# A change to a kernel

A Trainium2 kernel in raw Bass. Each change is traced through the code before it is run; then its result is given, and at the end why.

## The inputs

From the reference program:

~~~python
D_MODEL = 1024
BATCH = 1
SEQ = 512
DEPTH = 2
N_A = DEPTH // 2
N_B = DEPTH - N_A
RET_HEADS = 4
RET_QK_DIM = D_MODEL // RET_HEADS
RET_V_DIM = 2 * RET_QK_DIM
RET_V_TOTAL = RET_HEADS * RET_V_DIM
RET_CHUNK = 128
A_IN_WIDTH = 2 * D_MODEL + 2 * RET_V_TOTAL
SWA_HEAD_DIM = 64
SWA_Q_HEADS = D_MODEL // SWA_HEAD_DIM
SWA_KV_HEADS = SWA_Q_HEADS // 8
SWA_GROUP = SWA_Q_HEADS // SWA_KV_HEADS
SWA_Q_WIDTH = SWA_Q_HEADS * SWA_HEAD_DIM
KV_WIDTH = SWA_KV_HEADS * SWA_HEAD_DIM
WINDOW = 128
BLOCK = 128
REL_BUCKETS = 32
REL_MAX_DIST = 128
EPS = 1e-6
DEPTH_2 = 1
D_MIX = D_MODEL
MLA_HEADS = 4
MLA_NOPE = 128
MLA_ROPE = 64
MLA_QK = MLA_NOPE + MLA_ROPE
MLA_V = 128
MLA_Q_LORA = 384
MLA_KV_LORA = 256
DIFF_HEADS = 4
DIFF_DQK = 64
DIFF_DV = 2 * DIFF_DQK
IN_MLA = MLA_Q_LORA + MLA_KV_LORA + MLA_ROPE
IN_DIFF_Q = DIFF_HEADS * 2 * DIFF_DQK
IN_DIFF_V = DIFF_HEADS * DIFF_DV
IN_COLS = IN_MLA + 2 * IN_DIFF_Q + IN_DIFF_V
ROPE_THETA = 10000.0
Q_BLOCK = 128
RMS_EPS = 1e-6
def setup_inputs(seed=0):
    out = dict(first_inputs(seed))
    for name, value in second_inputs(seed + 1).items():
        if name != "x":
            out[name + "_2"] = value
    return out
def setup_inputs(seed=0):
    import zlib
    import numpy as np
    out = dict(_drawn_inputs(seed))
    spreads = {}
    factors = {'kv_norm_g': 8.0,
     'k_norm_g': 8.0,
     'b_norm_g': 8.0,
     'b_q_norm_g': 8.0,
     'b_sinks': 6.701,
     'ada_b_2': 4.533,
     'norm1_g_2': 8.0,
     'mla_q_lat_g_2': 22.472,
     'mla_w_q_up_2': 5.953,
     'mla_kv_lat_g_2': 24.598,
     'mla_w_kv_up_2': 3.583,
     'mla_q_g_2': 25.12,
     'mla_k_g_2': 8.0,
     'diff_q_g_2': 64.0,
     'diff_k_g_2': 64.0,
     'diff_lq1_2': 64.0,
     'diff_lk1_2': 64.0,
     'diff_lq2_2': 200.0,
     'diff_lk2_2': 8.0,
     'diff_subln_g_2': 200.0,
     'norm2_g_2': 8.0,
     'peer_w_q_2': 3.006,
     'peer_sub_keys_2': 3.026,
     'peer_u_2': 3.343,
     'peer_v_2': 3.0}
    for name, (base, spread) in spreads.items():
        noise = np.random.default_rng([zlib.crc32(name.encode()), seed]).standard_normal(out[name].shape)
        drawn = base * np.exp(spread * noise) if base else spread * noise
        out[name] = __import__('jax').numpy.asarray(drawn.astype(out[name].dtype))
    for name, factor in factors.items():
        out[name] = (out[name] * factor).astype(out[name].dtype)
    return out
~~~

## The kernel

This version passes the check below. Parts that the changes do not touch are left out, as marked.

~~~python
from collections import namedtuple
from contextlib import ExitStack
import numpy as np
import concourse.bass as bass
from concourse import mybir
F32 = mybir.dt.float32
U32 = mybir.dt.uint32
F32R = mybir.dt.float32r
F16 = mybir.dt.float16
ALU = mybir.AluOpType
ACT = mybir.ActivationFunctionType
AX = mybir.AxisListType
P = 128
T = 512
NT = T // P
D = 1024
KD = D // P
NB = 8
BANK = 512
# ... lines 20 to 32 left out
PEER_H, NKEYS, TOPK = 8, 128, 16
# ... lines 34 to 36 left out
GATHERED = 2
DENSE = NT - GATHERED
DT = DENSE * P
PAIR = 2
STEPS = NKEYS // PAIR
REGIONS = 4
RKEYS = NKEYS // REGIONS
RSTEPS = STEPS // REGIONS
# ... lines 45 to 48 left out
NE = DENSE
HEAD_STEPS = STEPS // PEER_H
# ... lines 51 to 62 left out
PIECE = 1024
NPIECE = 4
NEXPERTS = 8
# ... lines 66 to 135 left out
    for half in range(2):
# ... lines 137 to 166 left out
        for half in range(2) if v >= SWA_OUT and v % 2 else ():
# ... lines 168 to 171 left out
        for half in range(2) if t == 2 else ():
# ... lines 173 to 259 left out
    for n, what, at, heads, width in ((0, "ql", 0, 1, Q_LAT), (1, "kvl", 0, 1, KV_LAT), (1, "kpe", KV_LAT, 1, ROPE),
                                      (2, "dq", 0, 8, ROPE), (3, "dk", 0, 8, ROPE)):
# ... lines 262 to 267 left out
def network(nc, ins, out):
# ... lines 269 to 313 left out
    with ExitStack() as ctx:
# ... lines 315 to 318 left out
        def sem(name):
            return ctx.enter_context(nc.semaphore(name))
        xres = sb("xres", [P, NT, D])
        ring = sb("ring", [P, 3 * NPIECE * PIECE])
# ... lines 323 to 369 left out
        w_hi = [parts(f"w_hi{q}", "ring", (NPIECE + 2 * q) * PIECE, PIECE) for q in range(NPIECE)]
        w_lo = [parts(f"w_lo{q}", "ring", (NPIECE + 2 * q + 1) * PIECE, PIECE) for q in range(NPIECE)]
        x_hi = parts("x_hi", "hT", 0, KD, T)
        x_lo = {"a": parts("x_lo_a", "xres", 0, KD, T), "b": parts("x_lo_b", "work", 4096, KD, T),
# ... lines 374 to 381 left out
        gates = tables[:, 0:2048].rearrange("p (a d) -> p a d", a=2)
# ... lines 383 to 385 left out
        a_x, a_sq = W(8192, NT, D), W(20480, NT, D)
# ... lines 387 to 389 left out
        b_kvT, b_qT, b_xn, b_qn = W(0, KD, T), W(0, KD, T), W(16384, NT, D), W(8192, NT, D)
# ... lines 391 to 396 left out
        c_xn = W(0, NT, D)
# ... lines 398 to 414 left out
        d_xn, d_qT = W(4096, NT, D), W(23552, 4, DT)
        d_s = [W(5120 + g * DT, DENSE, NKEYS) for g in range(PEER_H)] + \
              [W(2048 + g * DT, DENSE, NKEYS) for g in range(PEER_H)]
# ... lines 418 to 427 left out
        late_s = xres[:, :, :].rearrange("p t (f u n) -> p (t f) u n", u=GATHERED, n=NKEYS)
        keys = W(20480, 2 * PEER_H, NKEYS)
        kept = [hT[:, k, 0:GATHERED * P] for k in range(KD)]
        iT, jT = xres[:, 0, 0:P].bitcast(F16), xres[:, 0, P:2 * P].bitcast(F16)
        gT = [xres[:, 0, 2 * P:3 * P].bitcast(F16), xres[:, 0, 3 * P:4 * P].bitcast(F16)]
        by_slot = lambda v: v[:, 0:GATHERED * SLOTS].rearrange("p (h u k) -> p h u k", u=GATHERED, k=TOPK)
        eidx = by_slot(consts[:, NKEYS:NKEYS + GATHERED * SLOTS].bitcast(U32))
        g_late = by_slot(consts[:, NKEYS + GATHERED * SLOTS:NKEYS + 2 * GATHERED * SLOTS])
        r_a, r_coef = by_slot(kept[5]), by_slot(kept[6])
        e_sum = kept[7][:, 0:GATHERED * PEER_H].rearrange("p (h u) -> p h u", u=GATHERED)
        e_inv = kept[7][:, 16:16 + GATHERED * PEER_H].rearrange("p (h u) -> p h u", u=GATHERED)
        r_y = [tables[:, 0:D], hT[:, 0:4, 0:GATHERED * P]]
        LateRanking = namedtuple("LateRanking", "rank eq sums sel")
        def late_places(place):
            def Y(at, *dims):
                n = int(np.prod(dims))
                v = place[:, at:at + n]
                return v.rearrange("p (a b) -> p a b", b=dims[-1]) if len(dims) == 2 else \
                    v.rearrange("p (a b c) -> p a b c", b=dims[1], c=dims[2]) if len(dims) == 3 else v
            n, k = GATHERED, GATHERED * TOPK
            return LateRanking(
                rank=Ranking(
                    scr=Y(0, 2 * n, NKEYS), cand=Y(512, n, SUMS), cscr=Y(784, n, SUMS), eq=None,
                    v=Y(1056, 2, n, TOPK), idxf=Y(1120, 2, n, TOPK), idx=Y(1184, 2, n, TOPK).bitcast(U32),
                    pos=Y(1248, 3, k).bitcast(U32), posf=Y(1344, 2, k), past=Y(1408, k)),
                eq=[Y(0, k, TOPK), Y(512, k, TOPK)], sums=Y(1440, n, TOPK), sel=Y(1472, 2, n, TOPK))
        late = [late_places(W(14336, 2048))] + [late_places(ring[:, 10240:12288])] * (PEER_H - 1)
        d_h2 = tables[:, 2048:4096].rearrange("p (t d) -> p t d", d=D)
        grid = W(0, RSTEPS, RSTEPS, PAIR * BATCH).rearrange("p x y (j t) -> p x y j t", t=BATCH)
        u_ring, v_ring = W(16384, 2, PAIR, KD, P), W(20480, 2, PAIR, D)
        twins = lambda v: v.bitcast(F16).rearrange("p (g n t) -> p g n t", g=BATCH // TWIN, t=TWIN)
        i_cols = consts[:, NKEYS + 2 * GATHERED * SLOTS:NKEYS + 2 * GATHERED * SLOTS + DT]
        wide_iota = consts[:, 0:NKEYS * TWIN // 2].bitcast(F16).rearrange("p (i t) -> p i t", t=TWIN)
        hot_i = [twins(ring[:, 8192 + b * 1024:8192 + (b + 1) * 1024]) for b in range(2)]
        hot_j = [[twins(v) for v in vs] for vs in ((ysum[:, 0:256], ysum[:, 256:512]), (spare[:, 0:256], spare[:, 256:512]))]
        g_rest = spare[:, 0:DT]
        experts = [W(8192 + r * 2 * D, 2 * D) for r in range(4)] + \
                  [ring[:, r * 2 * D:(r + 1) * 2 * D] for r in range(4)] + [ring[:, 8192:10240]]
        def row_place(slot):
            return slot if slot <= NEXPERTS else (slot - 1) % NEXPERTS
        def landings(slot):
            return 1 if slot <= NEXPERTS else (slot - 1) // NEXPERTS + 1
        def place_user_before(slot):
            return slot - (NEXPERTS + 1 if slot <= 2 * NEXPERTS else NEXPERTS)
        first_places = [experts[6], ring[:, 10240:12288]]
        first_u = [v.rearrange("p (j k i) -> p j k i", j=PAIR, k=KD) for v in first_places]
        u_slots = [u_ring[:, s] for s in range(2)]
        act_hot = [twins(v) for v in (experts[7][:, 0:D], experts[7][:, D:2 * D], experts[7][:, 0:D])]
# ... lines 476 to 481 stand in the diff
        piece_loaded = [sem(f"piece_loaded{s}") for s in range(NPIECE)]
        w_high = sem("w_high")
        w_split = sem("w_split")
        w_used = sem("w_used")
        x_high = sem("x_high")
        kvT_even = sem("kvT_even")
        kvT_odd = sem("kvT_odd")
        o_high = sem("o_high")
        x_low = sem("x_low")
        x_again = sem("x_again")
        x_loaded = [sem(f"x_loaded{t}") for t in range(NT)]
        const_loaded = sem("const_loaded")
        ret_loaded = sem("ret_loaded")
        row_loaded = sem("row_loaded")
        gate_bias = sem("gate_bias")
        bias_kept = sem("bias_kept")
        bias_loaded = sem("bias_loaded")
        made = sem("made")
        sq_done = sem("sq_done")
        ms_done = sem("ms_done")
        rr_done = sem("rr_done")
        xn_done = sem("xn_done")
        silu_c = sem("silu_c")
        ada_step = sem("ada_step")
        mod_done = sem("mod_done")
        qk_tmp = sem("qk_tmp")
        qk_done = sem("qk_done")
        z_sq = sem("z_sq")
        z_ms = sem("z_ms")
        z_p = sem("z_p")
        z_r = sem("z_r")
        bias_done = sem("bias_done")
        k_sq = sem("k_sq")
        k_ss = sem("k_ss")
        k_ms = sem("k_ms")
        k_r = sem("k_r")
        k_n = sem("k_n")
        hn_sq = sem("hn_sq")
        hn_ss = sem("hn_ss")
        hn_ms = sem("hn_ms")
        hn_r = sem("hn_r")
        kvl_scaled = sem("kvl_scaled")
        sw_s = sem("sw_s")
        sw_m = sem("sw_m")
        sw_d = sem("sw_d")
        sinks_done = sem("sinks_done")
        sw_e = sem("sw_e")
# ... lines 529 to 539 left out
        at_p = sem("at_p")
        at_rl = sem("at_rl")
        at_w = sem("at_w")
        od_sq = sem("od_sq")
        od_ms = sem("od_ms")
        od_r = sem("od_r")
        od_rr = sem("od_rr")
        od_scaled = sem("od_scaled")
        sub_done = sem("sub_done")
        out_tmp = sem("out_tmp")
        last_gate = sem("last_gate")
        route = sem("route")
        route_e = sem("route_e")
        routed = sem("routed")
        placed = sem("placed")
        pick_step = sem("pick_step")
        picked = sem("picked")
        keys_loaded = sem("keys_loaded")
        x_kept = sem("x_kept")
        late_step = sem("late_step")
        late_placed = sem("late_placed")
        late_exp = sem("late_exp")
        iota_ready = sem("iota_ready")
        gate_part = sem("gate_part")
        u_loaded = [sem(f"u_loaded{b}") for b in range(2)]
        first_u_loaded = [sem(f"first_u_loaded{n}") for n in range(2)]
        v_loaded = [sem(f"v_loaded{b}") for b in range(2)]
        hot_step = sem("hot_step")
        rows_weighted = sem("rows_weighted")
        weights_made = sem("weights_made")
        rows_summed = sem("rows_summed")
        hot_ready = sem("hot_ready")
        spread_summed = sem("spread_summed")
        one_made = sem("one_made")
        i_kept = sem("i_kept")
        squared = sem("squared")
        hot_act = sem("hot_act")
        last_sum = sem("last_sum")
        spread_kept = sem("spread_kept")
        u_done = sem("u_done")
        dense_gelu = sem("dense_gelu")
        dense_coef = sem("dense_coef")
        v_done = sem("v_done")
        g_loaded = [sem(f"g_loaded{r}") for r in range(NEXPERTS + 1)]
        g_used = sem("g_used")
        dotted = sem("dotted")
        gelu_done = sem("gelu_done")
# ... lines 587 to 592 stand in the diff
            eng.wait_ge(bank_full[b], use + 1)
            return ps[:, b, :]
        def taken(ins_, *key):
            ins_.then_inc(bank_free[jobs(*key)[0]], 1)
        def drained(eng, *key):
            b, use = jobs(*key)
            eng.wait_ge(bank_free[b], use + 1)
        def raw(*name):
            c = place[name]
            n = pieces[c].src.shape[1]
            at = c % NPIECE * PIECE
            return ring[:, at:at + n].rearrange("p (k c) -> p k c", k=pieces[c].kt)
        def arrived(eng, *name):
            c = place[name]
            eng.wait_ge(piece_loaded[c % NPIECE], 16 * (c // NPIECE + 1))
        def high_low(*name):
            q = split_at[name]
            n = splits[q].src.shape[1]
            return [v[q % NPIECE][:, 0:n].rearrange("p (k c) -> p k c", k=splits[q].kt) for v in (w_hi, w_lo)]
        def used(eng, piece):
            if piece.last is None:
                eng.wait_ge(w_used, counted[piece.name])
            else:
                full(eng, *piece.last)
        def sqbuf(n):
            return tmp[:, n % 2, :]
        block = ctx.enter_context(nc.Block())
        @block.sync
        def _(sp):
            def load_piece(c):
                at = c % NPIECE * PIECE
                sp.dma_start(ring[:, at:at + pieces[c].src.shape[1]], pieces[c].src).then_inc(piece_loaded[c % NPIECE], 16)
            load_piece(0)
            sp.dma_start(ident[:], ins["ident"]).then_inc(const_loaded, 16)
            for t in range(NT):
                sp.dma_start(a_x[:, t, :], ins["x"][t * P:(t + 1) * P, :]).then_inc(x_loaded[t], 16)
                if t == 0:
                    sp.dma_start(cols[:], ins["cols"]).then_inc(const_loaded, 16)
            for c, piece in enumerate(pieces):
                name = piece.name
                if c == 0:
                    continue
                if name == ("a_in", 1, 0):
                    sp.dma_start(trigA, ins["trig_a"]).then_inc(ret_loaded, 16)
                    sp.dma_start(decay, ins["decay"]).then_inc(ret_loaded, 16)
                if c >= NPIECE:
                    before = pieces[c - NPIECE]
                    if before.kind == "ada":
                        sp.wait_ge(ada_step, KD * before.name[1] + 2 * before.name[2] + 2)
                    elif before.kind == "split":
                        sp.wait_ge(w_split, split_at[before.name] + 1)
                    else:
                        full(sp, *before.last)
                load_piece(c)
                if name == ("pq", 0, 0):
                    full(sp, "mT", KD - 1)
                    sp.dma_start(keys[:], ins["sub_keys"].rearrange("p (a n) -> p a n", n=NKEYS)).then_inc(keys_loaded, 16)
                if name == ("a_out", 1, 0):
                    drained(sp, "ret_s", RET_H - 1, NT - 1)
                    sp.dma_start(gates, ins["gate_b"]).then_inc(gate_bias, 16)
                    full(sp, "a_in", 11, 3)
                    for t in range(NT):
                        sp.dma_start(xres[:, t, :], ins["x"][t * P:(t + 1) * P, :]).then_inc(x_again, 16)
            u_rows = ins["u_steps"].rearrange("n p c -> p n c")
            v_rows = ins["peer_v"].rearrange("(i n) d -> i n d", i=NKEYS)
            def load_u(n, b):
                sp.dma_start(u_ring[:, b, :, :, :].rearrange("p j k i -> p (j k i)").unsqueeze(1),
                             u_rows[:, bass.ds(n, 1), :]).then_inc(u_loaded[b], 16)
            def load_v(n, b):
                sp.dma_start(v_ring[:, b, :, :], v_rows[:, bass.ds(n * PAIR, PAIR), :]).then_inc(v_loaded[b], 16)
            for n in range(2):
                sp.dma_start(first_places[n].unsqueeze(1), u_rows[:, n:n + 1, :]).then_inc(first_u_loaded[n], 16)
            for n in range(2):
                load_u(n + 2, n)
            full(sp, "peer_l", 2 * PEER_H - 1)
            sp.wait_ge(picked, 2 * PEER_H - 1)
            sp.wait_ge(routed, 2)
            for n in range(2):
                load_v(n, n)
            with sp.Fori(1, STEPS // 2 - 1) as turn:
                for b in range(2):
                    n = turn * 2 + b
                    sp.wait_ge(v_done, n - 1)
                    load_v(n, b)
                    sp.wait_ge(u_done, n + 1)
                    load_u(n + 2, b)
# ... lines 679 to 685 stand in the diff
        @block.tensor
        def _(pe):
            opened = [0]
            def start(*key):
                assert jobs.number[key] == opened[0], key
                opened[0] += 1
                b, use = jobs(*key)
                if use:
                    pe.wait_ge(bank_free[b], use)
                return ps[:, b, :]
            def end(mm, *key):
                mm.then_inc(bank_full[jobs(*key)[0]], 1)
            def transposes(key, src, ready=None):
                o = start(*key)
                for t in range(NT):
                    s = src(t)
                    if ready is not None:
                        ready(t)
                    mm = pe.transpose(o[0:s.shape[1], t * P:(t + 1) * P], s, ident[:])
                end(mm, *key)
            def stream_transposes(name, xn, ready):
                def one(k, t):
                    mm = pe.transpose(ps[:, jobs(name, k)[0], t * P:(t + 1) * P], xn[:, t, k * P:(k + 1) * P], ident[:])
                    if t == NT - 1:
                        end(mm, name, k)
                for k in range(KD):
                    start(name, k)
                    for t in range(NT - 1):
                        if k == 0:
                            ready(t)
                        one(k, t)
                ready(NT - 1)
                for k in range(KD):
                    one(k, NT - 1)
            def project(keys_, names, x, tokens, width, tile_major=0, ready=[lambda k: None] * 2, order=range(4),
                        ahead=lambda i: None):
                os = {}
                steps, k = [], 0
                for name in names:
                    steps.append((name, range(k, k + splits[split_at[name]].kt)))
                    k += len(steps[-1][1])
                major = len(steps) - tile_major
                def one(i, name, ks):
                    whi, wlo = high_low(*name)
                    if name == names[0]:
                        os[i] = start(*keys_[i])
                    for a, columns in ((0, (0, 1)), (1, (0,))):
                        for k in ks:
                            if i == 0:
# ... lines 735 to 845 left out
            def swa_scores(v, i):
# ... lines 847 to 853 left out
                for m in range(2):
                    for half in range(2):
                        rows_ = slice(half * SWA_D, (half + 1) * SWA_D)
# ... lines 857 to 941 left out
            for n in range(n_units + ATT_LAG):
                if n < n_units:
                    kind, h, i = att_units[n]
                    q, N = slice(i * P, (i + 1) * P), (i + 1) * P
# ... lines 946 to 954 left out
                    else:
# ... lines 956 to 958 left out
                        for c in range(2):
                            rows_ = slice(c * ROPE, (c + 1) * ROPE)
# ... lines 961 to 970 left out
                for what, hh in TURNED.get(n, ()):
                    at = slice(hh * P, (hh + 1) * P)
# ... lines 973 to 1035 left out
            def key_scores(queries, name, g, buf):
                drained(pe, queries, g)
                o = start(name, g)
                for t in range(DENSE):
# ... lines 1040 to 1042 left out
            ALL, EARLY, LATE = range(KD), slice(GATHERED * P, T), slice(0, GATHERED * P)
# ... lines 1044 to 1063 left out
            def table(i, src):
                o = start("pairs", i)
                for t in range(DENSE):
# ... lines 1067 to 1069 left out
            pe.sem_inc(spread_summed, 2)
# ... lines 1071 to 1079 left out
            def spread_gates(m, s, hot):
# ... lines 1081 to 1086 left out
                mm.then_inc(spread_summed, 1)
# ... lines 1088 to 1095 left out
            def last_dense_v(n, s, load):
                pe.wait_ge(v_loaded[s], load)
                pe.wait_ge(dense_coef, n + 1)
                for t in range(DENSE):
# ... lines 1100 to 1106 left out
            def dense_v(n, s, load, first=False):
                pe.wait_ge(v_loaded[s], load)
                pe.wait_ge(dense_coef, n + 1)
                for j in range(PAIR):
                    for t in range(DENSE):
# ... lines 1112 to 1163 left out
            dense_v(STEPS - 2, STEPS % 2, STEPS // 2 * 16)
            last_dense_v(STEPS - 1, 1 - STEPS % 2, STEPS // 2 * 16)
            def sum_rows(u, weight, row, halves, first=False, last=False):
                for half in halves:
                    at = slice(half * BANK, (half + 1) * BANK)
# ... lines 1169 to 1172 left out
            for u in range(GATHERED):
                pe.wait_ge(g_used, (STEPS - 1) * STEP_ROWS - 2 * GATHERED + u + 1)
# ... lines 1175 to 1180 left out
                for halves in ((0, 1),) if u == 0 else ((0,), (1,)):
                    pe.wait_ge(weights_made, u + 1)
                    sum_rows(u, row_weight[0][u], row_v[0][row_place((STEPS - 1) * STEP_ROWS - GATHERED + u)], halves)
                    pe.wait_ge(weights_made, GATHERED + u + 1)
                    sum_rows(u, row_weight[2][u], row_v[0][row_place((STEPS - 1) * STEP_ROWS + u)], halves, last=True)
        @block.vector
        def _(dve):
            def stream_norm(n, xn, t, turn=None):
                dve.wait_ge(rr_done, NT * n + (t if turn is None else turn) + 1)
                dve.tensor_scalar(xn[:, t, :], xres[:, t, :], stat[:, 2, t:t + 1], None, ALU.mult).then_inc(xn_done, 1)
# ... lines 1191 to 1195 left out
            def add_residual(name, n, xn, gate=None, between=None, ahead_of_last=None):
                for half in range(2):
                    if half == 1 and between is not None:
                        between()
                    for t in range(NT):
# ... lines 1201 to 1205 left out
                        x = xres[:, t, half * BANK:(half + 1) * BANK]
# ... lines 1207 to 1232 left out
            def ada_out(n):
                part, half = ADA_ORDER[n] // 2, ADA_ORDER[n] % 2
                o = full(dve, "ada", n)
                if part in (2, 5):
                    g = gates[:, part // 3, half * BANK:(half + 1) * BANK]
# ... lines 1238 to 1400 left out
            def swa_limits(v):
                g = v % SWA_KV
                m_, d_ = swa_stat(0, v), swa_stat(1, v)
                at = slice(2 * SWA_JOBS * g, 2 * SWA_JOBS * (g + 1))
# ... lines 1405 to 1435 left out
            def swa_low(q, half):
                dve.wait_ge(o_high, RET_K + 2 * q + half + 1)
                at = slice(4 * half, 4 * half + 4), slice(q * P, (q + 1) * P)
# ... lines 1439 to 1557 left out
            def att_norm(n):
                kind, h, i = att_units[n]
                N = (i + 1) * P
                at = slice(n % 16, n % 16 + 1)
# ... lines 1562 to 1581 left out
            def att_out(n):
                kind, h, i = att_units[n]
                at = slice(n % 16, n % 16 + 1)
# ... lines 1585 to 1589 left out
            def att_scale(n):
                kind, h, i = att_units[n]
                at = slice(i * DIFF_H, (i + 1) * DIFF_H)
# ... lines 1593 to 1626 left out
            def add_last(half, t, i):
                o = full(dve, "c_out", half, t)
                x = xres[:, t, half * BANK:(half + 1) * BANK]
                dve.tensor_tensor(tmp[:, i % 2, :], o, gates[:, 0, half * BANK:(half + 1) * BANK],
# ... lines 1631 to 1841 left out
            def one_hot_j(region, m):
                dve.wait_ge(spread_summed, m + 1)
                dve.tensor_tensor(hot_j[m % 2][1], batch_of(jT, m, RKEYS), numbers(region * RKEYS, RKEYS),
                                  ALU.is_equal).then_inc(hot_step, 1)
            def one_hot_i(m):
                dve.tensor_tensor(hot_i[m % 2], batch_of(iT, m, NKEYS), numbers(0, NKEYS), ALU.is_equal)
            def weighted_j(m):
                dve.wait_ge(hot_step, m + 1)
                for part in range(PARTS):
                    last = dve.tensor_tensor(hot_j[m % 2][part], hot_j[m % 2][1], batch_of(gT[part], m, RKEYS), ALU.mult)
                last.then_inc(hot_ready, 1)
            coef_steps = Steps(coef_step)
            def dot_rows(n, pair, tiles=range(GATHERED)):
                h, k = n // HEAD_STEPS, n % HEAD_STEPS * STEP_K + pair
                for u in tiles:
                    slot = n * STEP_ROWS + pair * GATHERED + u
                    e = row_place(slot)
                    dve.wait_ge(g_loaded[e], 16 * landings(slot))
                    dve.tensor_tensor_reduce(out=experts[e][:, 0:D], in0=experts[e][:, 0:D], in1=d_h2[:, u, :],
                                             scale=1.0, scalar=0.0, op0=ALU.mult, op1=ALU.add,
                                             accum_out=r_a[:, h, u, k:k + 1]).then_inc(dotted, 1)
            def row_coefs(n, pairs=(0, STEP_K)):
                h, at = n // HEAD_STEPS, slice(n % HEAD_STEPS * STEP_K + pairs[0], n % HEAD_STEPS * STEP_K + pairs[1])
                if n % HEAD_STEPS == 0 and pairs[0] == 0:
                    dve.wait_ge(late_exp, GATHERED * (h + 1))
                    coef_steps(dve.reciprocal(e_inv[:, h, :], e_sum[:, h, :]))
                    coef_steps.settle()
                    coef_steps(dve.tensor_tensor(g_late[:, h], g_late[:, h],
                                                 e_inv[:, h, :].unsqueeze(2).to_broadcast([P, GATHERED, TOPK]), ALU.mult))
                    coef_steps.settle()
                dve.wait_ge(gelu_done, n + 1 + (n > 0 or pairs[0] > 0) + (n == STEPS - 1 and pairs[0] > 0))
                coef_steps(dve.tensor_tensor(r_coef[:, h, :, at], r_coef[:, h, :, at], g_late[:, h, :, at], ALU.mult))
            def add_rows(n, pair, tiles=range(GATHERED)):
                h, k = n // HEAD_STEPS, n % HEAD_STEPS * STEP_K + pair
                for u in tiles:
                    slot = n * STEP_ROWS + pair * GATHERED + u
                    if slot >= GATHERED:
                        dve.wait_ge(g_used, slot + 1 - GATHERED)
                    dve.scalar_tensor_tensor(r_y[u], row_v[u][row_place(slot)], r_coef[:, h, u, k:k + 1], r_y[u],
                                             ALU.mult, ALU.add).then_inc(g_used, 1)
            def last_sums(u, halves):
                slot = STEPS * STEP_ROWS - GATHERED + u
                for half in halves:
                    dve.wait_ge(rows_summed, 1 if u == 0 else 2 + half)
                    at = slice(half * BANK, (half + 1) * BANK)
                    dve.scalar_tensor_tensor(xres[:, u, at], row_v[0][row_place(slot)][:, at],
                                             r_coef[:, PEER_H - 1, u, TOPK - 1:TOPK], row_ps[u][:, half, :],
                                             ALU.mult, ALU.add).then_inc(last_sum, 1)
            def gathered_out(u, halves):
# ... lines 1891 to 1897 stand in the diff
                dve.tensor_tensor(xres[:, GATHERED + t, :], y, gates[:, 1, :], ALU.mult).then_inc(out_ready, 1)
            def gating(n):
                region = n // RSTEPS
                if n % RSTEPS == 0:
                    dve.wait_ge(spread_kept, (region + 1) * RSTEPS + 2)
                dve.wait_ge(dense_gelu, n + 1)
                gated = tmp[:, n % 2, :].rearrange("p (j b t) -> p j b t", b=RSTEPS, t=BATCH)
                gate = grid[:, n % RSTEPS] if region % 2 == 0 else grid[:, :, n % RSTEPS]
                dve.tensor_tensor(gated, gated, gate.rearrange("p b j t -> p j b t"), ALU.mult).then_inc(dense_coef, 1)
            for m in range(RSTEPS):
                one_hot_j(0, m)
                if m not in ACT_HOT:
                    one_hot_i(m)
                weighted_j(m)
                if m < 4:
                    late_piece(0, 4 + m)
            for i in range(GATHERED * 2):
                drained(dve, "h2", i)
            full(dve, "pqL", 2 * PEER_H - 1)
            dot_rows(0, 0, (0,))
            gating(0)
            dot_rows(0, 0, (1,))
            dve.wait_ge(y_zero, GATHERED)
            row_coefs(0, (0, 1))
            coef_steps.settle()
            add_rows(0, 0)
            dot_rows(0, 1)
            for n in range(STEPS - 1):
                region = n // RSTEPS
                batches = SPREAD_LATER[n] if n < len(SPREAD_LATER) else (n + RSTEPS,)
                if region + 1 < REGIONS:
                    for m in batches[0:1]:
                        one_hot_j(region + 1, m)
                        if m in DVE_HOT:
                            one_hot_i(m)
                elif n < STEPS - 2:
                    gating(n + 1)
                row_coefs(n, (0, STEP_K) if n else (1, 2))
                if region + 1 < REGIONS:
                    for m in batches[0:1]:
                        weighted_j(m)
                    for m in batches[1:2]:
                        one_hot_j(region + 1, m)
                        weighted_j(m)
                coef_steps.settle()
                if n == STEPS - 2:
                    dve.sem_inc(rows_weighted, 1)
                add_rows(n, 0 if n else 1)
                if n == STEPS - 3:
                    gating(STEPS - 1)
                elif n == STEPS - 2:
                    dense_out(0)
                dot_rows(n + 1, 0)
                if n == 0:
                    dve.wait_ge(u_done, 2)
                if n < len(FIRST_PIECES):
                    for piece in FIRST_PIECES[n]:
                        late_piece(1, piece)
                elif (n + 2) // HEAD_STEPS + 1 < PEER_H:
                    for piece in NEXT_PIECES[(n + 2) % HEAD_STEPS]:
                        late_piece((n + 2) // HEAD_STEPS + 1, piece)
                if region + 1 < REGIONS:
                    gating(n + 1)
                if 0 < n < STEPS - 2:
                    add_rows(n, 1)
                if n == STEPS - 2:
                    dense_out(1)
# ... lines 1965 to 1970 stand in the diff
        @block.scalar
        def _(act):
            split_n = [0]
            def high_parts(end):
                while split_n[0] < min(end, len(splits)):
                    q = split_n[0]
                    piece = splits[q]
                    if q >= NPIECE:
                        used(act, splits[q - NPIECE])
                    arrived(act, *piece.name)
                    n = piece.src.shape[1]
                    at = place[piece.name] % NPIECE * PIECE
                    act.activation(w_hi[q % NPIECE][:, 0:n], ring[:, at:at + n], ACT.Copy).then_inc(w_high, 1)
                    split_n[0] += 1
            def high_parts_for(*name):
                high_parts(split_at[name] + NPIECE)
            def stream_squares(n, xn, ready, tiles=range(NT)):
                for t in tiles:
                    ready(t)
                    act.activation(xn[:, t, :], xres[:, t, :], ACT.Square,
                                   accum_out=stat[:, 0, t:t + 1]).then_inc(sq_done, 1)
            act.wait_ge(const_loaded, 32)
            high_parts(1)
            for k in range(KD):
                o = full(act, "xT_a", k)
                act.activation(x_hi[:, k, :], o, ACT.Copy, scale=col("a_g", k)).then_inc(x_high, 1)
                if k % 2:
                    high_parts(min(k // 2 + 2, NPIECE))
            act.dma_start(bias_w, ins["rel_bias"]).then_inc(row_loaded, 16)
            act.dma_start(bias_hot, ins["bias_hot"]).then_inc(row_loaded, 16)
            act.dma_start(bias_mask, ins["bias_mask"]).then_inc(row_loaded, 16)
            act.dma_start(rows[:], ins["rows"]).then_inc(row_loaded, 16)
            act.dma_start(iota[:], ins["iota"]).then_inc(row_loaded, 16)
            act.dma_start(causal, ins["causal"]).then_inc(row_loaded, 16)
            act.dma_start(trig[:], ins["trig"]).then_inc(row_loaded, 16)
            for t in range(NT):
                act.wait_ge(x_loaded[t], 16)
                act.activation(a_sq[:, t, :], a_x[:, t, :], ACT.Square, accum_out=stat[:, 0, t:t + 1]).then_inc(sq_done, 1)
            act.activation(csil[:], col("c", 0, KD), ACT.Silu).then_inc(silu_c, 1)
            for n in range(12):
                high_parts_for("a_in", n, 3)
                if n == 9:
                    drained(act, "bias", 0)
                    act.dma_start(ins["bias_rows"].rearrange("p h u -> h p u"),
                                  bias_mask.unsqueeze(1).to_broadcast([SWA_H, P, 384])).then_inc(bias_kept, 16)
                if n == RET_H:
                    act.wait_ge(rr_done, NT)
                if n == 11:
# ... lines 2019 to 2106 left out
            def gated_high(q):
                for half in range(2):
                    act.wait_ge(sw_u, 2 * q + half + 1)
                    at = slice(4 * half, 4 * half + 4), slice(q * P, (q + 1) * P)
# ... lines 2111 to 2173 left out
            for n in range(n_units + ATT_LAG):
                if n < n_units:
                    kind, h, i = att_units[n]
                    N = (i + 1) * P
                    for c in range(1 if kind == "m" else 2):
# ... lines 2179 to 2182 left out
                        at = slice(n % 16, n % 16 + 1)
# ... lines 2184 to 2235 left out
            for t in range(NT):
                act.dma_start(out[t * P:(t + 1) * P, :], xres[:, t, :]).then_inc(x_kept, 16)
# ... lines 2238 to 2264 left out
            act.wait_ge(x_kept, 16 * NT)
# ... lines 2266 to 2272 left out
            def keep_gates(region, m):
                s, b = m % 2, m % RSTEPS
                dst = grid[:, :, b] if region % 2 == 0 else grid[:, b]
                act.wait_ge(spread_summed, m + 3)
# ... lines 2277 to 2328 left out
            def hot_tile(m):
                act.wait_ge(spread_summed, m + 1)
                if m == RSTEPS + 1:
                    act.wait_ge(g_used, NEXPERTS + 1)
                square_i(m, hot_i[m % 2])
                hot_from_squares(hot_i[m % 2])
            def row_gelu(n, pairs=(0, STEP_K)):
                h, s = n // HEAD_STEPS, n % HEAD_STEPS
                at = slice(s * STEP_K + pairs[0], s * STEP_K + pairs[1])
# ... lines 2338 to 2342 left out
            for n in range(STEPS):
                if 1 <= n < STEPS - RSTEPS:
                    gelu(n + 1)
                for m in TILES_AT[n] if n < len(TILES_AT) else (n + 1 + RSTEPS,):
                    if m < STEPS:
                        hot_tile(m)
                if n + RSTEPS < STEPS:
# ... lines 2350 to 2354 left out
                if n + 1 < STEPS:
                    if (n + 1) % HEAD_STEPS == 0:
                        late_exps((n + 1) // HEAD_STEPS)
                    if STEPS - RSTEPS < n + 2 < STEPS:
                        gelu(n + 2)
                    if n + 1 < STEPS - 1:
# ... lines 2361 to 2368 left out
            row_gelu(STEPS - 1, (0, 1))
            act.wait_ge(last_gate, GATHERED)
            act.wait_ge(gelu_done, STEPS + 1)
# ... lines 2372 to 2374 left out
            row_gelu(STEPS - 1, (1, 2))
        @block.gpsimd
        def _(pool):
# ... lines 2378 to 2389 left out
            def stream_rsqrt(n, order=range(NT)):
                for i, t in enumerate(order):
# ... lines 2392 to 2394 left out
                    at = slice(t, t + 1)
                    rsqrt(stat[:, 0, at], stat[:, 1, at], r_tok[:, at] if n == 0 else stat[:, 2, at], 1, D,
# ... lines 2397 to 2407 left out
            def low_parts(end):
                while split_n[0] < min(end, len(splits)):
# ... lines 2410 to 2414 left out
                    pool.tensor_tensor(w_lo[q % NPIECE][:, 0:n], ring[:, at:at + n], w_hi[q % NPIECE][:, 0:n],
# ... lines 2416 to 2453 left out
            for u in range(DIFF_H * NT):
# ... lines 2455 to 2458 left out
                at = slice(i * DIFF_H + h, i * DIFF_H + h + 1)
# ... lines 2460 to 2466 left out
                pool.tensor_tensor(rstat[:, 2, at], rstat[:, 1, at], minus_half[:, 0:1], ALU.pow).then_inc(od_r, 1)
            low_parts(len(splits))
            stream_rsqrt(3, LAST_ORDER)
            steps_done = 0
            for h in range(PEER_H):
                halves = range(2) if h + 1 < PEER_H else range(1)
                eq = [v.rearrange("p (t k) a -> p t k a", k=TOPK) for v in pick_eq[h % 2]]
                pool.wait_ge(placed, h + 1)
                for a in halves:
                    numbers = early[h % 2].idxf[:, a].unsqueeze(2).to_broadcast([P, NE, TOPK, TOPK])
                    pool.tensor_tensor(eq[a], eq[a], numbers, ALU.mult).then_inc(pick_step, 1)
                width = TOPK // 2
                while width:
                    steps_done += len(halves)
                    pool.wait_ge(pick_step, steps_done)
                    for a in halves:
                        if width > 1:
                            pool.tensor_tensor(eq[a][:, :, :, 0:width], eq[a][:, :, :, 0:width],
                                               eq[a][:, :, :, width:2 * width], ALU.add).then_inc(pick_step, 1)
                        else:
                            pool.tensor_tensor(r_sel[:, a, :, h, :], eq[a][:, :, :, 0], eq[a][:, :, :, 1],
                                               ALU.add).then_inc(picked, 1)
                    width //= 2
            pool.memset(astat[:, 0, 0:1], 1.0).then_inc(one_made, 1)
            pool.memset(r_y[0], 0.0).then_inc(y_zero, 1)
            for h in range(PEER_H):
                pool.wait_ge(late_placed, h + 1)
                for i in range(HEAD_STEPS * STEP_ROWS):
                    slot = h * HEAD_STEPS * STEP_ROWS + i
                    k, u = divmod(i, GATHERED)
                    if slot == NEXPERTS - 2:
                        pool.wait_ge(u_done, 1)
                    if slot == NEXPERTS - 1:
                        pool.wait_ge(spread_summed, ACT_HOT[-1] + 3)
                    if slot == NEXPERTS // 2:
                        full(pool, "pqL", 2 * PEER_H - 1)
                        pool.memset(r_y[1], 0.0).then_inc(y_zero, 1)
                    if slot == NEXPERTS:
                        pool.wait_ge(spread_summed, RSTEPS + 2)
                    if slot > NEXPERTS:
                        pool.wait_ge(g_used, place_user_before(slot) + 1)
                    pool.indirect_dma_start(
                        experts[row_place(slot)], None, ins["peer_uv"],
                        bass.IndirectOffsetOnAxis(ap=eidx[:, h, u, k:k + 1], axis=0)
                    ).then_inc(g_loaded[row_place(slot)], 16)
            pool.wait_ge(x_kept, 16 * NT)
            for i in range(DENSE):
# ... lines 2514 to 2523 stand in the diff
        w.reshape(k // P, P, n // width, width).transpose(2, 1, 0, 3)).reshape(n // width, P, (k // P) * width)
def _colvec(v):
    return np.ascontiguousarray(v.reshape(-1, P).T)
def shape_constants():
    f = np.float32
    c = {"ident": np.eye(P, dtype=f)}
    half = np.arange(P, dtype=f)
    lin = (half / f(P - 1)).astype(f)
    angle = (f(1.0) / np.power(f(10000.0), lin, dtype=f)).astype(f)
    arg = (np.arange(T, dtype=f)[None, :] * angle[:, None]).astype(f)
    c["trig_a"] = np.stack([np.cos(arg), np.sin(arg)], 1).astype(f)
    log_gamma = np.log((1.0 - 2.0 ** (-5.0 - np.arange(RET_H))).astype(f)).astype(f)
    diff = np.arange(T)[None, :] - np.arange(P)[:, None]
    dec = np.exp(np.maximum(diff, 0).astype(f)[:, None, :] * log_gamma[None, :, None]).astype(f)
    c["decay"] = (np.where(diff[:, None, :] >= 0, dec, 0) / 16).astype(f)
    col = np.arange(896)[None, :] - 384
    c["causal"] = np.where(col <= np.arange(P)[:, None], 0.0, NEG).astype(f)
    inv = (f(1.0) / np.power(f(10000.0), (np.arange(HALF, dtype=f) / f(HALF)), dtype=f)).astype(f)
    ang = (np.arange(T, dtype=f)[:, None] * inv[None, :]).astype(f).reshape(NT, P, HALF).transpose(1, 0, 2)
    c["trig"] = np.stack([np.cos(ang), np.sin(ang)], 1).astype(f)
    dist = 255 - np.arange(384)
    inside = (dist >= 0) & (dist < P)
    d = np.clip(dist, 0, P - 1)
    large = 16 + (np.log(np.maximum(d, 1).astype(f) / f(16)) / f(np.log(8.0)) * f(16)).astype(np.int32)
    bucket = np.where(d < 16, d, np.minimum(large, 31))
    c["bias_hot"] = ((np.arange(32)[:, None] == bucket[None, :]) & inside[None, :]).astype(f)
    c["bias_mask"] = np.broadcast_to(np.where(inside, 0.0, NEG).astype(f), (SWA_H, 384)).copy()
    return c
def lay_out(i):
    a = shape_constants()
    a["x"] = np.ascontiguousarray(i["x"].reshape(T, D))
    w = i["a_w_in"][0]
    qk = np.stack([w[:, :D].reshape(D, RET_H, P, 2), w[:, D:2 * D].reshape(D, RET_H, P, 2)], 2)
    qk = qk.transpose(0, 1, 2, 4, 3).reshape(D, 2 * D)
    a["a_w_in"] = _chunks(np.concatenate([qk, w[:, 2 * D:]], 1), BANK)
    wo = i["a_w_out"][0].reshape(2, KD, P, 2, BANK).transpose(3, 0, 2, 1, 4)
    a["a_w_out"] = np.ascontiguousarray(wo).reshape(4, P, KD * BANK)
    a["w_kv"] = _chunks(i["w_kv"], 256)[0]
    wb = i["b_w_in"][0]
    order = [4 * (t // 2) + 2 * half + t % 2 for t in range(8) for half in range(2)]
    q = wb[:, :D].reshape(D, SWA_H, SWA_D)[:, order, :].reshape(D, D)
    pairs = [SWA_H // SWA_KV * g + h for h in range(SWA_H // SWA_KV) for g in range(SWA_KV)]
    gate = wb[:, D:].reshape(D, SWA_H, SWA_D)[:, pairs, :].reshape(D, D)
    a["b_w_in"] = _chunks(np.concatenate([q, gate], 1), BANK)
    a["b_w_out"] = _chunks(i["b_w_out"][0].reshape(SWA_H, SWA_D, D)[pairs].reshape(D, D), BANK)
    a["rel_bias"] = np.ascontiguousarray(i["rel_bias"])
    wc = i["w_in_2"][0]
# ... lines 2571 to 2583 left out
    u = i["peer_u_2"][0].reshape(NKEYS, STEPS, PAIR, KD, P)
    a["u_steps"] = np.ascontiguousarray(u.transpose(1, 4, 2, 3, 0)).reshape(STEPS, P, PAIR * D)
# ... lines 2586 to 2598 left out
    ab = i["ada_b_2"].reshape(6, D)
    a["gate_b"] = every(np.concatenate([ab[2], ab[5]]))
    return {k: np.ascontiguousarray(v) for k, v in a.items()}
def build(nc, arrays):
    ins = {n: nc.dram_tensor(f"in_{n}", v.shape, F32, kind="ExternalInput").ap() for n, v in arrays.items()}
    ins["bias_rows"] = nc.dram_tensor("bias_rows", [P, SWA_H, 384], F32, kind="Internal").ap()
    out = nc.dram_tensor("out", [T, D], F32, kind="ExternalOutput").ap()
    network(nc, ins, out)
def kernel(**inputs):
# ... lines 2608 to 2614 left out
    return r.results[0]["out"].reshape(1, T, D)
~~~

## The check

Each version is built for the chip and then run in the instruction-level simulator with its race detector on. The run must end, and the outputs must be finite and agree with the reference within bounds. A version can fail by a data race, a semaphore race, a deadlock, NaN or inf, wrong values, a read of memory that it has not written, or a refusal by the build. The simulator fills memory that was never written with NaN and refuses most reads of bytes that still belong to an earlier tile.

## Change 1, to the kernel above

~~~diff
--- before.py
+++ after.py
@@ -476,6 +476,7 @@
         quarters = lambda v: v.rearrange("p (a b) -> p a b", b=GATHERED * P)
         row_weight = [[u_ring[:, 0, 0, i * GATHERED + u, :] for u in range(GATHERED)] for i in range(3)]
         row_ps = [ps[:, 6:8, :], ps[:, 4:6, :]]
+        kept_x = [ring[:, 8192 + u * D:8192 + (u + 1) * D] for u in range(GATHERED)]
         row_v = [[v[:, D:2 * D] for v in experts], [quarters(v[:, D:2 * D]) for v in experts]]
         bank_full = [sem(f"bank_full{b}") for b in range(NB)]
         bank_free = [sem(f"bank_free{b}") for b in range(NB)]
@@ -587,6 +588,8 @@
         coef_step = sem("coef_step")
         y_zero = sem("y_zero")
         out_ready = sem("out_ready")
+        kept_loaded = sem("kept_loaded")
+        half_gated = sem("half_gated")
         stored = sem("stored")
         def full(eng, *key):
             b, use = jobs(*key)
@@ -679,7 +682,17 @@
             for n in range(STEPS - 2, STEPS):
                 sp.wait_ge(v_done, n - 1)
                 load_v(n, n % 2)
+                if n == STEPS - 2:
+                    sp.wait_ge(x_kept, 16 * NT)
+                    sp.wait_ge(spread_summed, STEPS + 2)
+                    sp.wait_ge(g_used, NEXPERTS + 1)
+                    for u in range(GATHERED):
+                        sp.dma_start(kept_x[u], out[u * P:(u + 1) * P, :]).then_inc(kept_loaded, 16)
             sp.wait_ge(x_kept, 16 * NT)
+            for i in range(2 * GATHERED):
+                t, at = i // 2, slice(i % 2 * BANK, (i % 2 + 1) * BANK)
+                sp.wait_ge(out_ready, DENSE + i + 1)
+                sp.dma_start(out[t * P:(t + 1) * P, at], xres[:, t, at]).then_inc(stored, 16)
             sp.wait_ge(stored, 16 * (DENSE + 2 * GATHERED))
             sp.wait_ge(row_loaded, 16 * 7)
             sp.wait_ge(gate_bias, 16)
@@ -1891,7 +1904,9 @@
                 for half in halves:
                     at = slice(half * BANK, (half + 1) * BANK)
                     dve.wait_ge(last_sum, 2 * u + half + 1)
-                    dve.tensor_tensor(xres[:, u, at], xres[:, u, at], gates[:, 1, at], ALU.mult).then_inc(out_ready, 1)
+                    dve.tensor_tensor(xres[:, u, at], xres[:, u, at], gates[:, 1, at], ALU.mult).then_inc(half_gated, 1)
+                    dve.wait_ge(half_gated, 2 * u + half + 1)
+                    dve.tensor_tensor(xres[:, u, at], xres[:, u, at], kept_x[u][:, at], ALU.add).then_inc(out_ready, 1)
             def dense_out(t):
                 dve.wait_ge(v_done, STEPS + t)
                 y = ps[:, 2 * t:2 * t + 2, :].rearrange("p b d -> p (b d)")
@@ -1965,6 +1980,7 @@
                 dot_rows(n + 1, 1)
             row_coefs(STEPS - 1, (1, 2))
             coef_steps.settle()
+            dve.wait_ge(kept_loaded, 16 * GATHERED)
             for u, halves in ((0, (0, 1)), (1, (0,)), (1, (1,))):
                 last_sums(u, halves)
                 gathered_out(u, halves)
@@ -2514,10 +2530,6 @@
                 t = GATHERED + i
                 pool.wait_ge(out_ready, i + 1)
                 pool.dma_start(out[t * P:(t + 1) * P, :], xres[:, t, :], accum_op=ALU.add).then_inc(stored, 16)
-            for i in range(2 * GATHERED):
-                t, at = i // 2, slice(i % 2 * BANK, (i % 2 + 1) * BANK)
-                pool.wait_ge(out_ready, DENSE + i + 1)
-                pool.dma_start(out[t * P:(t + 1) * P, at], xres[:, t, at], accum_op=ALU.add).then_inc(stored, 16)
 def _chunks(w, width):
     k, n = w.shape
     return np.ascontiguousarray(
~~~

### Trace

1. The diff, hunk by hunk.
   - Hunk 1: the name `kept_x`, two views of `ring`, columns 8192:9216 and 9216:10240.
   - Hunk 2: two semaphores, `kept_loaded` and `half_gated`.
   - Hunk 3: on sync, at n = STEPS - 2, three waits and two loads of `out` rows 0:256 into `kept_x`; after the `x_kept` wait, four stores of half tiles that count on `stored`.
   - Hunk 4: `gathered_out` counts its multiply on `half_gated`, waits on it, then adds `kept_x` and counts `out_ready`.
   - Hunk 5: vector waits `kept_loaded` 32 before the last sums.
   - Hunk 6: the four accumulating gpsimd stores go.

2. Constants: NKEYS = 128 and PAIR = 2 give STEPS = 64; RSTEPS = 16; HEAD_STEPS = 8. There are 8 heads x 16 picks x 2 tiles = 256 slots, so STEP_ROWS = 4. `ring` has 3 x 4 x 1024 = 12288 columns, so `kept_x` ends inside it and no space is added.

3. Who else holds ring columns 8192:10240? `hot_i[0]` is 8192:9216, `hot_i[1]` is 9216:10240, and `experts[8]` is `ring[:, 8192:10240]`. The late places in `ring` and `first_places[1]` are 10240:12288; `experts[4..7]` end at 8192. The split weights there belong to the projections, before the one-hot phase. Two late owners must therefore be finished.

4. Is `hot_i` free when the load starts? The tensor engine runs `pe.sem_inc(spread_summed, 2)` and each `spread_gates` ends with `mm.then_inc(spread_summed, 1)`. After tile 0 the value is 3, after tile 17 it is 20, after tile 63 it is 66. `hot_tile(m)` waits m + 1, so tile 17 waits 18, which is tile 15 read; that is the two-buffer rule. `sp.wait_ge(spread_summed, STEPS + 2)` asks 66, so the last matmul that reads a hot tile is complete, and the increment sits on a matmul. The Trainium skill's PSUM page states that increments attached to the producing instruction fire on completion. The writes of those tiles precede the reads, and tiles stop at `if m < STEPS`.

5. Is `experts[8]` free? `row_place(slot)` returns 8 only for slot 8; slot 9 maps to 0 and slot 16 to 7. Slot 8 belongs to n = 2, pair 0, tile 0. Vector waits `g_loaded[8]`, dots it, and `add_rows` counts `g_used` in slot order, so value 9 means slots 0 to 8 are read. `sp.wait_ge(g_used, NEXPERTS + 1)` asks 9. That owner closes as well.

6. Can those waits starve sync of the loads behind them? At n = 62 sync waits `v_done` 61, loads v 62, then waits. `x_kept` reaches 64 from scalar's four stores, for which scalar itself waits before the dense steps. Tile 63 is formed around step 47, since m = n + RSTEPS and `keep_gates` of tile 63 also needs 66. The tensor engine does not need v 63 for that. `g_used` 9 arrives near step 2. All three are reachable before load_v(63), and its own wait `v_done` 62 is unchanged. No cycle appears. The loop's last `load_u` is u 63, already issued.

7. Is the content of `kept_x` right? `out[u * P:(u + 1) * P, :]` for u = 0, 1 was written from `xres[:, t, :]` by scalar with `x_kept`; sync waits the full 64, the total of four transfers. The Trainium skill's DMA page says only the full count means all data landed. The gpsimd accumulations touch rows 256:512 only. So each `kept_x[u]` holds the residual tile, shape [128, 1024], written before any read.

8. Is the read of `kept_x` ordered? Vector runs `dve.wait_ge(kept_loaded, 16 * GATHERED)`, 32, the sum of both loads, so no partial count of one can stand for the other. Vector reaches it after `row_coefs(63, (1, 2))`; sync issued the loads without needing anything that follows that wait.

9. Vector's own read after write. The multiply writes `xres[:, u, at]` and counts `half_gated`; the add waits `2 * u + half + 1`. The calls are (0, halves 0 and 1), (1, half 0), (1, half 1): values 1, 2, 3, 4 against waits 1, 2, 3, 4. The skill's vector page warns that the pipeline flush alone does not make such a read safe; here the semaphore is present. The multiply still waits `last_sum` by the same numbers. Both add inputs are SBUF, fp32, start at partition 0, with [128, 512] each.

10. Store counts. `dense_out(0)` and `dense_out(1)`, both at n = 62, bring `out_ready` to 2. The adds bring 3, 4, 5, 6. Sync's i = 0..3 wait 3..6 with t = 0, 0, 1, 1 and halves 0, 1, 0, 1, matching the vector order. The count now sits on the add, not on the multiply, so a half-finished tile cannot be sent.

11. Does a plain store race with the earlier `out` load on the same rows? The store follows `out_ready` >= 3, which follows vector's wait on `kept_loaded` 32, so the load has landed. The initial writes are covered by `x_kept`. Plain stores suit the hardware descriptor queue; nothing accumulates or casts there.

12. `stored` is now counted from two queues: gpsimd 2 x 16 and sync 4 x 16. Its only printed wait is 16 x (2 + 4) = 96, the total, which no subset meets. The gpsimd block keeps its `x_kept` wait and `out_ready` 1 and 2 for its two stores, so the removed loop takes no wait that others need.

13. Arithmetic: the earlier result was residual plus gated sum through DMA accumulation; it is now the same fp32 sum on vector. Lines of `spread_gates` are partly left out, but its increment is printed.

14. Weighing: the riskiest new access is the load into columns 8192:10240 of `ring`, closed by `sp.wait_ge(spread_summed, STEPS + 2)` together with `sp.wait_ge(g_used, NEXPERTS + 1)`. The in-place add is closed by `half_gated`, and the DRAM overwrite by `kept_loaded`. No fault remains on the printed lines, so the version should pass.

Verdict before the run: it passes the check (chance of passing: 90 in 100).

### Result

The version failed with a semaphore race.

~~~text
SemaphoreRace: SP (I-554) increments semaphore 243:stored from 32 to 48 and is not ordered after Pool (I-17606)'s wait for it >= 32, which can be met by Pool (I-17590) (incremented it to 16), Pool (I-17592) (incremented it to 32) and also by Pool (I-17592) (incremented it to 32) and this update: on hardware the wait may pass after either.
~~~

## Trying a fix

The message names one semaphore and two queues. Pool (I-17606) waits `stored` >= 32, which its own I-17590 and I-17592 bring to 16 and 32: the two accumulating stores of rows 256:512. SP (I-554) adds 16 on the same semaphore. No printed gpsimd line waits on `stored`, so this is likely a closing wait that covers the queue's own DMAs. The four sync stores wait for `out_ready` and `x_kept`, neither of which follows Pool's stores landing or its wait, so an SP increment can stand in for one of Pool's. Hunk 3's `.then_inc(stored, 16)` set it off; step 12 checked only the wait for 96. Sync's stores need a count apart from Pool's. `kept_loaded` serves without another semaphore: vector's wait for 32 precedes every `out_ready` that releases them. Sync must then wait both totals.

~~~diff
--- before.py
+++ after.py
@@ -693,6 +693,7 @@
                 t, at = i // 2, slice(i % 2 * BANK, (i % 2 + 1) * BANK)
                 sp.wait_ge(out_ready, DENSE + i + 1)
-                sp.dma_start(out[t * P:(t + 1) * P, at], xres[:, t, at]).then_inc(stored, 16)
-            sp.wait_ge(stored, 16 * (DENSE + 2 * GATHERED))
+                sp.dma_start(out[t * P:(t + 1) * P, at], xres[:, t, at]).then_inc(kept_loaded, 16)
+            sp.wait_ge(stored, 16 * DENSE)
+            sp.wait_ge(kept_loaded, 16 * 3 * GATHERED)
             sp.wait_ge(row_loaded, 16 * 7)
             sp.wait_ge(gate_bias, 16)
~~~

`stored` now receives only Pool's two increments, so both its waits for 32 count exactly those. `kept_loaded` reaches 32 by the loads and 96 by the four stores; each store follows vector's wait for 32 through `out_ready`, so its increment cannot meet that wait early. Sync ends on 32 and 96, both totals. No semaphore or space is added. The remaining risk is a second fault, hidden so far, in the new use of `ring` or at the block's end. Chance of passing: 85 in 100.

The patched version passed the check.

The pass confirms that a count for sync's stores apart from Pool's removes the ambiguity; it does not show where Pool's wait comes from, and the patched version was not run on a chip. The patch cures the fault and keeps the whole change. It adds no order beyond the counts: `kept_loaded` serves both loads and stores, which rests on vector's wait for 32 coming before the stores. No other printed place needs the same repair.

## Why change 1 failed

A wait for at least a count is safe against an increment that it did not count and that can stand in for a counted one only if that increment is ordered after the wait, or after the increments that the wait counted. Before the change all six stores on this semaphore were issued by Pool.

The Trainium skill's DMA page says two DMAs in flight sharing one semaphore can satisfy a wait before one has landed. Whether a chip is harmed is unclear: sync still waited for the full total, and what Pool's wait guards is not printed.

The trace in hindsight. Step 12 stopped short: "Its only printed wait is 16 x (2 + 4) = 96, the total, which no subset meets." The sentence holds for that wait, but it does not clear the semaphore. The step noticed that `stored` was now counted from two queues, and then tested only sync's wait. It left out of account a wait on Pool's own share that does not stand in the source.

The printed change already showed one semaphore incremented by two engines with no order between the two sets of stores. Anyone who allows that the build may close Pool's transfers by a wait on their count could have seen that 32 is ambiguous. Step 14 then ranked the ring load as the riskiest access and omitted `stored` altogether, so its "No fault remains on the printed lines" rested on step 12 and was wrong.

The counts that steps 4, 5, 8 and 10 rely on (66, 9, 32, 3 to 6) agree with the printed lines.

To carry over. When a change lets a second engine's DMAs increment a semaphore, check every wait on it. Each increment that a wait does not count and that can stand in for a counted one must be ordered after that wait or after the increments that it counted; here neither holds: count Pool's and sync's DMAs apart. A total that closes one engine's wait does not close a wait on the other engine's share, which may not stand in the source.
